# A change to a kernel

A Trainium2 kernel in Tile. Each change is traced through the code before it is run; then its result is given, and at the end why.

## The inputs

From the reference program:

~~~python
D_MODEL = 1024
BATCH = 1
SEQ = 256
DEPTH = 1
DEC_BATCH = 1
DEC_SEQ = 1024
PAST_LEN = 128
D_SSM = D_MODEL // 2
SSM_GROUP = 16
N_GROUPS = D_SSM // SSM_GROUP
STATE = 64
D_ATTN = D_MODEL // 2
N_HEADS = 4
HEAD_DIM = D_ATTN // (2 * N_HEADS)
Q_BLOCK = 128
ROPE_THETA = 10000.0
NORM_EPS = 1e-6
SUBLN_EPS = 1e-5
DT_MIN = 1e-3
DT_MAX = 1e-1
N_IN = 2 * D_SSM + 4 * D_ATTN + 2 * D_MODEL
kernel_name = "hybrid_s5_diffattn_gated_encoder"
_drawn_inputs = setup_inputs
def setup_inputs(seed: int = 0) -> dict:
    key = jax.random.key(seed)
    ks = jax.random.split(key, 24)
    f32 = jnp.float32
    nrm = lambda k, s: jax.random.normal(k, s, f32)
    n_idx = jnp.arange(STATE, dtype=f32)
    a_re = -0.5 + 0.01 * nrm(ks[4], (DEPTH, 2, N_GROUPS, STATE))
    a_im = jnp.pi * n_idx + 0.01 * nrm(ks[5], (DEPTH, 2, N_GROUPS, STATE))
    log_dt = jax.random.uniform(ks[6], (DEPTH, 2, N_GROUPS), f32,
                                math.log(DT_MIN), math.log(DT_MAX))
    b_scale = (2.0 * SSM_GROUP) ** -0.5
    c_scale = (2.0 * STATE) ** -0.5
    return {
        "x_prompt": nrm(ks[0], (BATCH, SEQ, D_MODEL)),
        "x_sample": nrm(ks[1], (DEC_BATCH, DEC_SEQ, D_MODEL)),
        "norm_g": 1.0 + 0.01 * nrm(ks[2], (DEPTH, D_MODEL)),
        "w_in": nrm(ks[3], (DEPTH, D_MODEL, N_IN)) * D_MODEL ** -0.5,
        "ssm_a_re": a_re,
        "ssm_a_im": a_im,
        "ssm_log_dt": log_dt,
        "ssm_b_re": nrm(ks[7], (DEPTH, 2, N_GROUPS, STATE, SSM_GROUP)) * b_scale,
        "ssm_b_im": nrm(ks[8], (DEPTH, 2, N_GROUPS, STATE, SSM_GROUP)) * b_scale,
        "ssm_c_re": nrm(ks[9], (DEPTH, 2, N_GROUPS, SSM_GROUP, STATE)) * c_scale,
        "ssm_c_im": nrm(ks[10], (DEPTH, 2, N_GROUPS, SSM_GROUP, STATE)) * c_scale,
        "ssm_d": nrm(ks[11], (DEPTH, D_SSM)),
        "w_glu": nrm(ks[12], (DEPTH, D_SSM, D_SSM)) * D_SSM ** -0.5,
        "b_glu": 0.01 * nrm(ks[13], (DEPTH, D_SSM)),
        "lambda_q1": 0.1 * nrm(ks[14], (DEPTH, HEAD_DIM)),
        "lambda_k1": 0.1 * nrm(ks[15], (DEPTH, HEAD_DIM)),
        "lambda_q2": 0.1 * nrm(ks[16], (DEPTH, HEAD_DIM)),
        "lambda_k2": 0.1 * nrm(ks[17], (DEPTH, HEAD_DIM)),
        "subln_g": 1.0 + 0.01 * nrm(ks[18], (DEPTH, 2 * HEAD_DIM)),
        "w_branch": nrm(ks[19], (DEPTH, 2, D_SSM, D_MODEL)) * D_SSM ** -0.5,
        "w_out": nrm(ks[20], (DEPTH, D_MODEL, D_MODEL)) * D_MODEL ** -0.5,
        "final_g": 1.0 + 0.01 * nrm(ks[21], (D_MODEL,)),
    }
def setup_inputs(seed=0):
    import zlib
    import numpy as np
    out = dict(_drawn_inputs(seed))
    spreads = {}
    factors = {'norm_g': 8.0,
     'ssm_a_re': 64.0,
     'ssm_a_im': 46.264,
     'ssm_log_dt': 46.976,
     'ssm_b_re': 64.0,
     'ssm_b_im': 64.0,
     'ssm_c_re': 64.0,
     'ssm_c_im': 64.0,
     'b_glu': 64.0,
     'lambda_q1': 8.0,
     'subln_g': 55.551,
     'final_g': 30.255}
    for name, (base, spread) in spreads.items():
        noise = np.random.default_rng([zlib.crc32(name.encode()), seed]).standard_normal(out[name].shape)
        drawn = base * np.exp(spread * noise) if base else spread * noise
        out[name] = __import__('jax').numpy.asarray(drawn.astype(out[name].dtype))
    for name, factor in factors.items():
        out[name] = (out[name] * factor).astype(out[name].dtype)
    return out
~~~

## The kernel

This version passes the check below. Parts that the changes do not touch are left out, as marked.

~~~python
import math
from contextlib import ExitStack
import numpy as np
import concourse.bass as bass
import concourse.tile as tile
from concourse import mybir
from concourse.masks import make_identity
from concourse._compat import with_exitstack
F32 = mybir.dt.float32
F32R = mybir.dt.float32r
I32 = mybir.dt.int32
AF = mybir.ActivationFunctionType
ALU = mybir.AluOpType
AX = mybir.AxisListType
PSUM = bass.MemoryType.PSUM
D = 1024
KD = 8
DH = 512
LL = 1024
LS = 256
NT = LL + LS
T = 8
JL = LL // T
JS = LS // T
J = JL + JS
NG = 32
GC = 16
NH = 4
HD = 64
EPS = 1e-6
SUB_EPS = 1e-5
LAM_INIT = 0.8 - 0.6 * math.exp(0.0)
CHUNKS = ((0, 512), (512, 512), (1024, 256))
MAGIC = 12582912.0
O_XS, O_ZS, O_Q, O_K, O_V, O_ZA, O_GS, O_GA = 0, 512, 1024, 1536, 2048, 2560, 3072, 4096
def exp_accurate(nc, eng, pool, out, x, tag):
    shape = list(x.shape)
    w = lambda s, dt=F32: pool.tile(shape, dt, tag=f"{tag}{s}", name=f"{tag}{s}")
# ... lines 39 to 57 left out
def sincos_accurate(nc, eng, pool, c_out, s_out, th, tag):
    shape = list(th.shape)
    w = lambda s: pool.tile(shape, F32, tag=f"{tag}{s}", name=f"{tag}{s}")
# ... lines 61 to 90 left out
def cmul(eng, o_re, o_im, a_re, a_im, b_re, b_im, t, u):
    eng.tensor_tensor(t, a_im, b_im, op=ALU.mult)
    eng.tensor_tensor(u, a_im, b_re, op=ALU.mult)
    eng.tensor_tensor(o_im, a_re, b_im, op=ALU.mult)
    eng.tensor_tensor(o_im, o_im, u, op=ALU.add)
    eng.tensor_tensor(u, a_re, b_re, op=ALU.mult)
    eng.tensor_tensor(o_re, u, t, op=ALU.subtract)
def bc(ap, axis, n):
    shape = list(ap.shape)
    shape.insert(axis, n)
    return ap.unsqueeze(axis).broadcast_to(shape)
# ... lines 102 to 107 left out
):
    nc = tc.nc
    V, G, A, PE, SP = nc.vector, nc.gpsimd, nc.scalar, nc.tensor, nc.sync
    w_in_v = w_in[0].rearrange("(k p) n -> p k n", p=128)
    def dram(shape, dtype, name):
        return tc.dram_tile(shape, dtype, name=name)
    xs_d = [dram([T, 128, J], F32, f"xs_d{i}") for i in range(4)]
    gy_d = [dram([T, 128, J], F32, f"gy_d{i}") for i in range(4)]
    zs_d = [dram([128, NT], F32, f"zs_d{i}") for i in range(4)]
    za_d = [dram([128, NT], F32, f"za_d{i}") for i in range(4)]
    gs_d = [dram([128, NT], F32, f"gs_d{i}") for i in range(8)]
    ga_d = [dram([128, NT], F32, f"ga_d{i}") for i in range(8)]
# ... lines 120 to 123 left out
    ya_d = [dram([128, NT], F32, f"ya_d{i}") for i in range(NH)]
    NPB = NG // 2
# ... lines 126 to 129 left out
    cp = ctx.enter_context(tc.tile_pool(name="const", bufs=1))
    wp = ctx.enter_context(tc.tile_pool(name="wp", bufs=2))
    ps_mm = ctx.enter_context(tc.tile_pool(name="ps_mm", bufs=1, space=PSUM))
    ps_tr = ctx.enter_context(tc.tile_pool(name="ps_tr", bufs=2, space=PSUM))
    ident = cp.tile([128, 128], F32, name="ident")
    make_identity(nc, ident)
    ones_e = cp.tile([128, 128], F32, name="ones_e")
    G.memset(ones_e, 1.0 / 128.0)
    eps_sub = cp.tile([128, 1], F32, name="eps_sub")
    G.memset(eps_sub, SUB_EPS)
    mhalf = cp.tile([128, 1], F32, name="mhalf")
    G.memset(mhalf, -0.5)
    nlam = cp.tile([128, 1], F32, name="nlam")
    r8 = cp.tile([128, NG], F32, name="r8")
    dcol = cp.tile([128, NG], F32, name="dcol")
    rmask = cp.tile([128, J], F32, name="rmask")
    mm_extra = []
    mm_cnt = [0]
    def mm_bank():
        mm_cnt[0] += 1
        pool = mm_extra[0] if mm_extra and mm_cnt[0] % 2 else ps_mm
        t = pool.tile([128, 512], F32, tag="mm", name="mm")
        return t
    def tr_bank():
        t = ps_tr.tile([128, 512], F32, tag="tr", name="tr")
        return t
    def rstd_newton(pool, out, ss, n, eps, tag):
        m = pool.tile([128, 1], F32, tag=f"{tag}m", name=f"{tag}m")
        l = pool.tile([128, 1], F32, tag=f"{tag}l", name=f"{tag}l")
        V.tensor_scalar(m, ss, 1.0 / n, eps, op0=ALU.mult, op1=ALU.add)
        G.tensor_tensor(l, m, mhalf, op=ALU.pow)
        V.tensor_tensor(m, m, l, op=ALU.mult)
        V.tensor_tensor(m, m, l, op=ALU.mult)
        V.tensor_scalar(m, m, -0.5, 1.5, op0=ALU.mult, op1=ALU.add)
        V.tensor_tensor(out, m, l, op=ALU.mult)
    def x_rows(i):
        if i < 8:
            return [(slice(0, 128), x_sample[0].rearrange("(j t) d -> t j d", t=T)[i])]
        v = x_prompt[0].rearrange("(j t) d -> t j d", t=T)
        return [(slice(32 * t, 32 * t + 32), v[4 * (i - 8) + t]) for t in range(4)]
    def y_rows(i):
        if i < 8:
            return [(slice(0, 128), y_sample[0].rearrange("(j t) d -> t j d", t=T)[i])]
        v = y_prompt[0].rearrange("(j t) d -> t j d", t=T)
        return [(slice(32 * t, 32 * t + 32), v[4 * (i - 8) + t]) for t in range(4)]
    hp_ctx = ExitStack()
    hp = hp_ctx.enter_context(tc.tile_pool(name="hT", bufs=1, side="right"))
    hTh = hp.tile([128, KD, NT], F32R, name="hTh")
    hTl = hp.tile([128, KD, NT], F32R, name="hTl")
    def w_stage(col, q=None):
        st = wp.tile([128, KD, 128], F32, tag="wst", name="wst")
        (q or SP).dma_start(st, w_in_v[:, :, col:col + 128])
        return st
    extra = []
    w_cnt = [0]
    def w_pair_tiles():
        pool = wp
        w_cnt[0] += 1
        if extra and w_cnt[0] % 3 == 0:
            pool = extra[0]
        h = pool.tile([128, KD, 128], F32R, tag="wh", name="wh")
        l = pool.tile([128, KD, 128], F32R, tag="wl", name="wl")
        return h, l
    def w_split(st, e=V):
        h, l = w_pair_tiles()
        A.copy(h, st)
        e.tensor_tensor(l, st, h, op=ALU.subtract)
        return h, l
    def proj_chunk(wh, wl, c0, n):
        ps = mm_bank()
        for k in range(KD):
            PE.matmul(ps[:, :n], wh[:, k, :], hTh[:, k, c0:c0 + n], start=(k == 0), stop=False)
            PE.matmul(ps[:, :n], wh[:, k, :], hTl[:, k, c0:c0 + n], start=False, stop=False)
            PE.matmul(ps[:, :n], wl[:, k, :], hTh[:, k, c0:c0 + n], start=False, stop=(k == KD - 1))
        return ps
    prep_ctx = ExitStack()
    pp = prep_ctx.enter_context(tc.tile_pool(name="prep", bufs=1, side="right"))
    def prep_gen():
# ... lines 208 to 210 left out
        hmask = pp.tile([128, 2], F32, name="hmask")
# ... lines 212 to 214 left out
        are = pp.tile([128, NG], F32, name="are")
        aim = pp.tile([128, NG], F32, name="aim")
        dt = pp.tile([128, NG], F32, name="dt")
        an = pp.tile([NG, 2, 128], F32, name="an")
        for i, src in enumerate((a_re, a_im)):
            for n in range(2):
                SP.dma_start(an[:, i, n * 64:(n + 1) * 64], src[0, n])
        dn = pp.tile([NG, T, GC], F32, name="dn")
# ... lines 223 to 225 left out
        Br = pp.tile([128, NG, GC], F32, name="Br")
        Bi = pp.tile([128, NG, GC], F32, name="Bi")
        for t_, src in ((Br, b_re), (Bi, b_im)):
            for n in range(2):
                SP.dma_start(t_[n * 64:(n + 1) * 64], src[0, n].rearrange("g p c -> p g c"))
        cn = [pp.tile([128, 4, 128], F32, tag=t_, name="cn") for t_ in ("Tlr", "Tli")]
        for i, src in enumerate((c_re, c_im)):
# ... lines 233 to 235 left out
        lam4 = pp.tile([128, 4, HD], F32, name="lam4")
        for i, src in enumerate((lq1, lk1, lq2, lk2)):
            SP.dma_start(lam4[:, i, :], src[0:1].broadcast_to([128, HD]))
        ps = tr_bank()
# ... lines 240 to 245 left out
        Cr = pp.tile([128, NG, GC], F32, name="Cr")
        Ci = pp.tile([128, NG, GC], F32, name="Ci")
        for i, dst in enumerate((Cr, Ci)):
# ... lines 249 to 253 left out
        sc = lambda nme: pp.tile([128, NG], F32, tag=nme, name=nme)
        ls = pp.tile([128, 2], F32, name="ls")
# ... lines 256 to 258 left out
        le = pp.tile([128, 2], F32, name="le")
        exp_accurate(nc, V, pp, le, ls, "xl")
        G.tensor_tensor(nlam, le[:, 1:2], le[:, 0:1], op=ALU.subtract)
        G.tensor_scalar(nlam, nlam, LAM_INIT, None, op0=ALU.subtract)
# ... lines 263 to 266 left out
        G.tensor_tensor(er, are, dt, op=ALU.mult)
        G.tensor_tensor(th, aim, dt, op=ALU.mult)
# ... lines 269 to 272 left out
        Pr = pp.tile([128, 9, NG], F32, name="Pr")
        Pi = pp.tile([128, 9, NG], F32, name="Pi")
# ... lines 275 to 278 left out
        pt = pp.tile([128, 4, NG], F32, name="pt")
        pu = pp.tile([128, 4, NG], F32, name="pu")
# ... lines 281 to 284 left out
        G.tensor_tensor(r8, mag, mag, op=ALU.mult)
        G.tensor_tensor(r8, r8, r8, op=ALU.mult)
        G.tensor_tensor(r8, r8, r8, op=ALU.mult)
# ... lines 288 to 291 left out
        G.tensor_tensor(rc, are, are, op=ALU.mult)
        G.tensor_tensor(t1, aim, aim, op=ALU.mult)
        G.tensor_tensor(rc, rc, t1, op=ALU.add)
        V.reciprocal(rc, rc)
        G.tensor_tensor(Gr, nr, are, op=ALU.mult)
        G.tensor_tensor(t1, Pi[:, 1, :], aim, op=ALU.mult)
        G.tensor_tensor(Gr, Gr, t1, op=ALU.add)
        G.tensor_tensor(Gr, Gr, rc, op=ALU.mult)
        G.tensor_tensor(Gi, Pi[:, 1, :], are, op=ALU.mult)
        G.tensor_tensor(t1, nr, aim, op=ALU.mult)
        G.tensor_tensor(Gi, Gi, t1, op=ALU.subtract)
        G.tensor_tensor(Gi, Gi, rc, op=ALU.mult)
# ... lines 304 to 315 left out
        Tlr = pp.tile([128, NG, 16], F32, tag="Tlr", name="Tlr")
        Tli = pp.tile([128, NG, 16], F32, tag="Tli", name="Tli")
        Thr = pp.tile([128, NG, 10], F32, name="Thr")
        Thi = pp.tile([128, NG, 10], F32, name="Thi")
        bt = pp.tile([128, NG, 8], F32, name="bt")
        bu = pp.tile([128, NG, 8], F32, name="bu")
# ... lines 322 to 335 left out
        PBr = pp.tile([128, T, NG], F32, name="PBr")
        PBi = pp.tile([128, T, NG], F32, name="PBi")
        PCr = pp.tile([128, T, NG], F32, name="PCr")
        PCi = pp.tile([128, T, NG], F32, name="PCi")
# ... lines 340 to 344 left out
        Fr = pp.tile([128, T, NG], F32, name="Fr")
        Fi = pp.tile([128, T, NG], F32, name="Fi")
        ft = pp.tile([128, T, NG], F32, name="ft")
        fu = pp.tile([128, T, NG], F32, name="fu")
        cmul(G, Fr, Fi, PBr, PBi, bc(Hr, 1, T), bc(Hi, 1, T), ft, fu)
        yield "loop"
        qq = prep_ctx.enter_context(tc.tile_pool(name="prepl", bufs=1, side="right"))
        by_g = lambda ap, g2: ap.rearrange("p t g -> p g t")[:, g2]
        for pb in range(NPB):
            gs = slice(2 * pb, 2 * pb + 2)
            Bb = qq.tile([128, 2, 48], F32, tag="Bb", name="Bb", bufs=2)
            s1 = qq.tile([128, 2, 16], F32, tag="s1", name="s1")
            s2 = qq.tile([128, 2, 16], F32, tag="s2", name="s2")
# ... lines 358 to 360 left out
            Bm = qq.tile([128, 2, 2, 48], F32, tag="Bm", name="Bm", bufs=2)
            for n in range(2):
                G.tensor_scalar(Bm[:, n], Bb, hmask[:, n:n + 1], None, op0=ALU.mult)
            Cn = qq.tile([128, 2, 16], F32, tag="Cn", name="Cn", bufs=2)
            G.tensor_scalar(Cn, Ci[:, gs], -1.0, None, op0=ALU.mult)
            wbp = qq.tile([128, 2, 2, T, GC], F32, tag="wbp", name="wbp")
            e1 = qq.tile([128, 2, T, GC], F32, tag="e1", name="e1")
            e2 = qq.tile([128, 2, T, GC], F32, tag="e2", name="e2")
# ... lines 369 to 375 left out
            wbt = qq.tile([128, 512], F32, tag="wbt", name="wbt")
# ... lines 377 to 379 left out
            wc = qq.tile([128, 2, 2, T, GC], F32, tag="wc", name="wc", bufs=2)
            d1 = qq.tile([128, 2, T, GC], F32, tag="d1", name="d1")
            d2 = qq.tile([128, 2, T, GC], F32, tag="d2", name="d2")
# ... lines 383 to 405 left out
            kt = qq.tile([64, 240], F32, tag="kt", name="kt", bufs=2)
# ... lines 407 to 410 left out
            tt = qq.tile([128, 2, 2, J], F32, tag="tt", name="tt")
            h1 = qq.tile([128, 2, J], F32, tag="h1", name="h1")
            h2 = qq.tile([128, 2, J], F32, tag="h2", name="h2")
# ... lines 414 to 420 left out
    def step_prep(n=1, loop=True):
        for _ in range(n):
            if in_loop[0] and not loop:
                return
            if next(prep, None) == "loop":
                in_loop[0] = True
    mm_ctx = ExitStack()
    mm_extra.append(mm_ctx.enter_context(tc.tile_pool(name="ps_mx", bufs=1, space=PSUM)))
    with ExitStack() as p0:
        xp = p0.enter_context(tc.tile_pool(name="xp", bufs=2))
        vp = p0.enter_context(tc.tile_pool(name="vp", bufs=1))
        Wvh = vp.tile([128, KD, DH], F32R, name="Wvh")
        Wvl = vp.tile([128, KD, DH], F32R, name="Wvl")
        gB = vp.tile([128, D], F32, name="gB")
        xt = {}
        def load_x(i):
            t = xp.tile([128, D], F32, tag="x", name="x", bufs=2)
            for rs, src in x_rows(i):
                SP.dma_start(t[rs], src)
            xt[i] = t
        def norm_x(i):
            t = xt.pop(i)
            xn = xp.tile([128, D], F32, tag="xn", name="xn", bufs=1)
            ss = xp.tile([128, 1], F32, tag="ss", name="ss")
            r = xp.tile([128, 1], F32, tag="r", name="r")
# ... lines 446 to 470 left out
        for i in range(10):
# ... lines 472 to 481 left out
            vh = xp.tile([128, DH], F32R, tag="vh", name="vh", bufs=1)
            vl = xp.tile([128, DH], F32R, tag="vl", name="vl", bufs=1)
# ... lines 484 to 488 left out
    with ExitStack() as p1:
        rp = p1.enter_context(tc.tile_pool(name="rp", bufs=1))
        extra.append(rp)
        cosT = rp.tile([128, NT], F32, name="cosT")
        sinT = rp.tile([128, NT], F32, name="sinT")
# ... lines 494 to 496 left out
        for ft in range(4):
# ... lines 498 to 500 left out
            for c0, n in CHUNKS:
                ps = proj_chunk(wh, wl, c0, n)
                xo = rp.tile([128, 512], F32, tag="xo", name="xo", bufs=2)
# ... lines 504 to 510 left out
        def pair_split(col):
            lh, ll_ = w_pair_tiles()
            hh, hl = w_pair_tiles()
            for b in range(2):
                st = w_stage(col + b * 128)
                sv = st.rearrange("p k (t f d) -> p k t f d", t=2, f=2)
                for f, (h, l) in enumerate(((lh, ll_), (hh, hl))):
                    hv = h[:, :, b * 64:(b + 1) * 64].rearrange("p k (t d) -> p k t d", t=2)
                    lv = l[:, :, b * 64:(b + 1) * 64].rearrange("p k (t d) -> p k t d", t=2)
                    A.copy(hv, sv[:, :, :, f, :])
                    V.tensor_tensor(lv, sv[:, :, :, f, :], hv, op=ALU.subtract)
            return (lh, ll_), (hh, hl)
        for base, dst in ((O_Q, q_d), (O_K, k_d)):
            for pr in range(2):
                lo_w, hi_w = pair_split(base + pr * 256)
                for c0, n in CHUNKS:
                    m = [rp.tile([128, 512], F32, tag=f"m{x}", name=f"m{x}") for x in range(4)]
# ... lines 528 to 537 left out
                    for f, src in ((0, m[0]), (1, m[3])):
                        oh = rp.tile([128, 512], F32R, tag=f"oh{f}", name=f"oh{f}")
                        ol = rp.tile([128, 512], F32R, tag=f"ol{f}", name=f"ol{f}")
# ... lines 541 to 553 left out
    def filler_gen():
        ws = [w_split(w_stage(tiles[0][1], A), G), w_split(w_stage(tiles[1][1], A), G)]
        for i, (dst, _) in enumerate(tiles):
            wh, wl = ws.pop(0)
            for ci, (c0, n) in enumerate(CHUNKS):
                ps = proj_chunk(wh, wl, c0, n)
                zo = wp.tile([128, 512], F32, tag="zo", name="zo")
# ... lines 561 to 567 left out
    def fill(n):
        for _ in range(n):
            next(filler, None)
    with ExitStack() as p2:
        sp_ = p2.enter_context(tc.tile_pool(name="s5", bufs=1))
        ps_b = p2.enter_context(tc.tile_pool(name="ps_b", bufs=1, space=PSUM))
        NB = 4
        NBLK = NG // NB
        U = {}
        M = {}
        Y = {}
        def load_u(q):
            u = sp_.tile([128, 8, J], F32, tag="U", name="U", bufs=2)
            for t in range(T):
                SP.dma_start(u[t * 16:(t + 1) * 16], xs_d[q][t].rearrange("(g c) j -> c g j", c=GC))
            mt = sp_.tile([128, 8, 128], F32, tag="mt", name="mt", bufs=2)
            for t in range(T):
                SP.dma_start(mt[t * 16:(t + 1) * 16],
                             kt_d[q][:, :, (7 - t) * 16:(7 - t) * 16 + 128].rearrange("g c w -> c g w"))
            M[q] = mt
            U[q] = u
        def load_blk(b):
            tb = sp_.tile([128, 2, NB, J], F32, tag="tb", name="tb", bufs=2)
            wb = sp_.tile([128, 2, NB, 128], F32, tag="wb", name="wb")
            wc = sp_.tile([128, 2, NB, 128], F32, tag="wcm", name="wcm", bufs=2)
            for h in range(2):
                pb = 2 * b + h
                gsl = slice(2 * h, 2 * h + 2)
                SP.dma_start(wb[:, :, gsl], wb_d[pb])
                SP.dma_start(tb[:, :, gsl], tt_d[pb])
                SP.dma_start(wc[:, :, gsl], wc_d[pb])
            return tb, wb, wc
        load_u(0)
        blk = load_blk(0)
        for b in range(NBLK):
            q, gb = b // 2, (b % 2) * NB
            if b % 2 == 0:
                Y[q] = sp_.tile([128, 8, J], F32, tag="Y", name="Y", bufs=1)
# ... lines 606 to 609 left out
            rt = sp_.tile([128, NB, J], F32, tag="rt", name="rt")
            G.tensor_tensor(rt, bc(rmask, 1, NB), bc(r8[:, b * NB:(b + 1) * NB], 2, J), op=ALU.mult)
            bm = sp_.tile([128, 2, NB, J], F32, tag="bm", name="bm", bufs=2)
            for h in range(NB // 2):
                pr_ = ps_b.tile([128, 2, J], F32, tag="pr", name="pr")
                pi_ = ps_b.tile([128, 2, J], F32, tag="pi", name="pi")
# ... lines 616 to 618 left out
                t1 = sp_.tile([128, 2, J], F32, tag="t1", name="t1")
                t2 = sp_.tile([128, 2, J], F32, tag="t2", name="t2")
# ... lines 621 to 630 left out
            for r in range(2):
                zz = sp_.tile([128, n + 2], F32, tag=f"z{r}", name=f"z{r}")
# ... lines 633 to 641 left out
            e = sp_.tile([128, 2, NB, J], F32, tag="e", name="e")
            f1 = sp_.tile([128, NB, J], F32, tag="f1", name="f1")
            f2 = sp_.tile([128, NB, J], F32, tag="f2", name="f2")
# ... lines 645 to 652 left out
            for h in range(NB // 2):
                py = ps_b.tile([128, 2, J], F32, tag="py", name="py", bufs=2)
# ... lines 655 to 663 left out
            if b % 2 == 1:
                g1 = sp_.tile([128, 8, J], F32, tag="g1", name="g1")
# ... lines 666 to 672 left out
    with ExitStack() as p3:
        ap = p3.enter_context(tc.tile_pool(name="att", bufs=1))
        ps_s = p3.enter_context(tc.tile_pool(name="ps_s", bufs=1, space=PSUM))
        grp = [None]
        def tile3(tag):
            t = ap.tile([128, 768], F32, tag=tag, name=tag)
            return t
        def load_head(h):
            qs, kh, kl = [], [], []
            pr, cb = h // 2, (h % 2) * 2
            for t in range(2):
                a_ = ap.tile([128, NT], F32R, tag=f"q{t}", name=f"q{t}")
                SP.dma_start(a_.bitcast(F32), q_d[pr][cb + t].rearrange("s d n -> (s d) n"))
                qs.append(a_)
                for hl, lst in ((0, kh), (1, kl)):
                    a_ = ap.tile([128, NT], F32R, tag=f"k{hl}{t}", name=f"k{hl}{t}")
# ... lines 689 to 691 left out
            vh = ap.tile([128, 10, 128], F32R, tag="vh", name="vh")
            vl = ap.tile([128, 10, 128], F32R, tag="vl", name="vl")
# ... lines 694 to 696 left out
        def unit_scores(hd, qt):
# ... lines 698 to 700 left out
            sm = ap.tile([128, 2], F32, tag="sm", name="sm", bufs=2)
            for t in range(2):
                S = ps_s.tile([128, LL], F32, tag=f"S{t}", name=f"S{t}")
# ... lines 704 to 708 left out
                mx = ap.tile([128, 1], F32, tag=f"mx{t}", name=f"mx{t}", bufs=2)
                V.tensor_reduce(mx, S[:, :nk], axis=AX.X, op=ALU.max)
                V.tensor_scalar(mx, mx, -1.0 / math.sqrt(HD), None, op0=ALU.mult)
                p = ap.tile([128, LL], F32, tag=f"p{t}", name=f"p{t}", bufs=2 - t)
# ... lines 713 to 715 left out
            rs = ap.tile([128, 2], F32, tag="rs", name="rs", bufs=2)
# ... lines 717 to 721 left out
        def unit_transpose(w, wTh, wTl, qi, nk):
            for hf in range(0, nk // 128, 4):
                m = min(4, nk // 128 - hf)
                ps = tr_bank()
                for s in range(m):
                    kt = hf + s
                    PE.transpose(ps[:, s * 128:(s + 1) * 128], w[:, kt * 128:(kt + 1) * 128], ident)
                pv = ps[:, :m * 128].rearrange("p (k n) -> p k n", n=128)
                sl = (slice(None), slice(hf, hf + m), slice(qi * 128, qi * 128 + 128))
                A.copy(wTh[sl], pv)
                V.tensor_tensor(wTl[sl], pv, wTh[sl], op=ALU.subtract)
        def pair_out(h, hd, pi, wTh, wTl):
            vh, vl = hd[3:]
            kt0, nkt = (0, 8) if pi < 4 else (8, 2)
            ps = ps_s.tile([128, 512], F32, tag="pv", name="pv")
            for kt in range(nkt):
                PE.matmul(ps[:, :256], vh[:, kt0 + kt], wTh[:, kt], start=(kt == 0), stop=False)
                PE.matmul(ps[:, :256], vl[:, kt0 + kt], wTh[:, kt], start=False, stop=False)
                PE.matmul(ps[:, :256], vh[:, kt0 + kt], wTl[:, kt], start=False, stop=(kt == nkt - 1))
            if pi in (0, 3):
                grp[0] = (tile3("ya"), tile3("ms"))
            ya = grp[0][0]
            o = (pi % 3) * 256
            sq = ap.tile([128, 256], F32, tag="sq", name="sq")
            A.copy(ya[:, o:o + 256], ps[:, :256])
            A.activation(sq, ps[:, :256], AF.Square)
            return sq, grp[0]
        def pair_norm(h, pi, sq, g_):
            ps = tr_bank()
            ya, ms = g_
            o = (pi % 3) * 256
            PE.matmul(ps[:, :256], ones_e, sq, start=True, stop=True)
            A.activation(ms[:, o:o + 256], ps[:, :256], AF.Identity, bias=eps_sub)
            if pi not in (2, 4):
                return
            n = o + 256
            rr = tile3("rr")
            A.activation(rr[:, :n], ms[:, :n], AF.Ln)
            A.activation(rr[:, :n], rr[:, :n], AF.Exp, scale=-0.5)
            for c in range(0, n, 256):
                sl = slice(c, c + 256)
                G.tensor_tensor(ms[:, sl], ms[:, sl], rr[:, sl], op=ALU.mult)
                G.tensor_tensor(ms[:, sl], ms[:, sl], rr[:, sl], op=ALU.mult)
                G.tensor_scalar(ms[:, sl], ms[:, sl], -0.5, 1.5, op0=ALU.mult, op1=ALU.add)
                G.tensor_tensor(ms[:, sl], ms[:, sl], rr[:, sl], op=ALU.mult)
                G.tensor_tensor(ya[:, sl], ya[:, sl], ms[:, sl], op=ALU.mult)
            b0 = 0 if pi == 2 else 768
            SP.dma_start(ya_d[h][:, b0:b0 + n], ya[:, :n])
        pend_norm = None
        for h in range(NH):
            hd = load_head(h)
            for pi in range(5):
                nk = LL if pi < 4 else LS
                wTh = ap.tile([128, 8, 256], F32R, tag="wTh", name="wTh", bufs=2)
                wTl = ap.tile([128, 8, 256], F32R, tag="wTl", name="wTl", bufs=2)
# ... lines 777 to 785 left out
    fill(100)
    hp_ctx.close()
    with ExitStack() as p4:
        mp = p4.enter_context(tc.tile_pool(name="mrg", bufs=1))
        ps_x = p4.enter_context(tc.tile_pool(name="ps_x", bufs=5, space=PSUM))
        w_glu_v = w_glu[0].rearrange("(k p) n -> p k n", p=128)
        w_br_v = [w_branch[0, i].rearrange("(k p) n -> p k n", p=128) for i in range(2)]
        w_out_v = w_out[0].rearrange("(k p) n -> p k n", p=128)
        GT = 640
        HB = 320
        subg = mp.tile([128, 1], F32, name="subg")
        bglu = mp.tile([128, 4], F32, name="bglu")
        finB = mp.tile([128, D], F32, name="finB")
        SP.dma_start(subg, subln_g[0].unsqueeze(1))
        SP.dma_start(bglu, b_glu[0].rearrange("(f p) -> p f", p=128))
        SP.dma_start(finB, final_g.unsqueeze(0).broadcast_to([128, D]))
        V.tensor_scalar(subg, subg, 1.0 - LAM_INIT, None, op0=ALU.mult)
        def xbank():
            t = ps_x.tile([128, 512], F32, tag="xb", name="xb")
            return t
        def split_into(h, l, src):
            A.copy(h, src)
            V.tensor_tensor(l, src, h, op=ALU.subtract)
        def mm3(ps, n, pairs):
            last = len(pairs) - 1
            for i, (sh, sl, mh, ml) in enumerate(pairs):
                PE.matmul(ps[:, :n], sh, mh, start=(i == 0), stop=False)
                PE.matmul(ps[:, :n], sh, ml, start=False, stop=False)
                PE.matmul(ps[:, :n], sl, mh, start=False, stop=(i == last))
        def load_wq(view, c0, n, kk):
            h = mp.tile([128, 8 * 256], F32R, tag="wqh", name="wqh", bufs=2)
            l = mp.tile([128, 8 * 256], F32R, tag="wql", name="wql", bufs=2)
            hv = h.rearrange("p (k n) -> p k n", k=kk)
            lv = l.rearrange("p (k n) -> p k n", k=kk)
            step = 1024 // kk
            for o in range(0, n, step):
                st = wp.tile([128, 1024], F32, tag="wst", name="wst")
                sv = st.rearrange("p (k n) -> p k n", k=kk)
                SP.dma_start(sv, view[:, :, c0 + o:c0 + o + step])
                split_into(hv[:, :, o:o + step], lv[:, :, o:o + step], sv)
            return hv, lv
        def load_wb(f):
            h = wp.tile([128, 2, 4, 128], F32R, tag="wh", name="wh")
            l = wp.tile([128, 2, 4, 128], F32R, tag="wl", name="wl")
            st = wp.tile([128, 2, 4, 128], F32, tag="wst", name="wst")
            for i in range(2):
                SP.dma_start(st[:, i], w_br_v[i][:, :, f * 128:(f + 1) * 128])
            split_into(h, l, st)
            return h, l
        def tmp(tag, bufs=1):
            t = mp.tile([128, GT], F32, tag=tag, name=tag, bufs=bufs)
            return t
        for grp in range(2):
            t0 = grp * GT
            tk = slice(t0, t0 + GT)
            mh = mp.tile([128, 8, GT], F32R, tag="mh", name="mh")
            ml = mp.tile([128, 8, GT], F32R, tag="ml", name="ml")
            ysh = mp.tile([128, 4, GT], F32R, tag="ysh", name="ysh")
            ysl = mp.tile([128, 4, GT], F32R, tag="ysl", name="ysl")
            yah = mp.tile([128, 4, GT], F32R, tag="yah", name="yah")
            yal = mp.tile([128, 4, GT], F32R, tag="yal", name="yal")
            gh, gl = load_wq(w_glu_v, 0, DH, 4)
            gy = mp.tile([128, 4, GT], F32, tag="gy", name="gy")
            for k in range(4):
                if grp == 0:
                    SP.dma_start(gy[:, k].rearrange("p (t j) -> p t j", j=JL),
                                 gy_d[k][0:5, :, 0:JL].rearrange("t p j -> p t j"))
                else:
                    SP.dma_start(gy[:, k, 0:3 * JL].rearrange("p (t j) -> p t j", j=JL),
                                 gy_d[k][5:8, :, 0:JL].rearrange("t p j -> p t j"))
                    SP.dma_start(gy[:, k, 3 * JL:GT].rearrange("p (t j) -> p t j", j=JS),
                                 gy_d[k][:, :, JL:J].rearrange("t p j -> p t j"))
                split_into(mh[:, k], ml[:, k], gy[:, k])
            for f in range(4):
                zt = tmp("zt", 2)
                SP.dma_start(zt, zs_d[f][:, tk])
                sg = tmp("sg")
                A.activation(sg, zt, AF.Sigmoid)
                G.tensor_tensor(zt, zt, sg, op=ALU.mult)
                V.tensor_tensor(gy[:, f], gy[:, f], zt, op=ALU.mult)
                fs = slice(f * 128, f * 128 + 128)
                s_ = tmp("s_")
                for c in range(2):
                    cs_ = slice(c * HB, (c + 1) * HB)
                    ps = xbank()
                    mm3(ps, HB, [(gh[:, k, fs], gl[:, k, fs], mh[:, k, cs_], ml[:, k, cs_]) for k in range(4)])
                    A.activation(s_[:, cs_], ps[:, :HB], AF.Sigmoid, bias=bglu[:, f:f + 1])
                V.tensor_tensor(gy[:, f], gy[:, f], s_, op=ALU.mult)
                split_into(ysh[:, f], ysl[:, f], gy[:, f])
            for f in range(4):
                zt = tmp("zt", 2)
                SP.dma_start(zt, za_d[f][:, tk])
                yt = tmp("yt", 2)
                SP.dma_start(yt, ya_d[f][:, tk])
                sg = tmp("sg")
                A.activation(sg, zt, AF.Sigmoid)
                G.tensor_tensor(zt, zt, sg, op=ALU.mult)
                V.scalar_tensor_tensor(yt, yt, subg[:, 0:1], zt, op0=ALU.mult, op1=ALU.mult)
                split_into(yah[:, f], yal[:, f], yt)
            wb = load_wb(0)
            for f in range(8):
                bh, bl = wb
                if f < 7:
                    wb = load_wb(f + 1)
                s1, s2 = tmp("zt", 2), tmp("yt", 2)
                SP.dma_start(s1, gs_d[f][:, tk])
                SP.dma_start(s2, ga_d[f][:, tk])
                A.activation(s1, s1, AF.Sigmoid)
                A.activation(s2, s2, AF.Sigmoid)
                for c in range(2):
                    cs_ = slice(c * HB, (c + 1) * HB)
                    p1_, p2_ = xbank(), xbank()
                    mm3(p1_, HB, [(bh[:, 0, k], bl[:, 0, k], ysh[:, k, cs_], ysl[:, k, cs_]) for k in range(4)])
                    mm3(p2_, HB, [(bh[:, 1, k], bl[:, 1, k], yah[:, k, cs_], yal[:, k, cs_]) for k in range(4)])
                    V.tensor_tensor(s1[:, cs_], p1_[:, :HB], s1[:, cs_], op=ALU.mult)
                    V.tensor_tensor(s2[:, cs_], p2_[:, :HB], s2[:, cs_], op=ALU.mult)
                V.tensor_tensor(s1, s1, s2, op=ALU.add)
                split_into(mh[:, f], ml[:, f], s1)
            ot = []
            for i in range(5):
                o_ = mp.tile([128, D], F32, tag=f"o{i}", name=f"o{i}")
                for rs, src in x_rows(grp * 5 + i):
                    SP.dma_start(o_[rs], src)
                ot.append(o_)
            for qd in range(4):
                oh_, ol_ = load_wq(w_out_v, qd * 256, 256, 8)
                for i in range(5):
                    ps = xbank()
                    ts_ = slice(i * 128, i * 128 + 128)
                    for k in range(8):
                        PE.matmul(ps[:, :256], mh[:, k, ts_], oh_[:, k], start=(k == 0), stop=False)
                        PE.matmul(ps[:, :256], mh[:, k, ts_], ol_[:, k], start=False, stop=False)
                        PE.matmul(ps[:, :256], ml[:, k, ts_], oh_[:, k], start=False, stop=(k == 7))
                    oq = ot[i][:, qd * 256:(qd + 1) * 256]
                    V.tensor_tensor(oq, ps[:, :256], oq, op=ALU.add)
                    if qd == 3:
                        jk = mp.tile([128, D], F32, tag="jk", name="jk")
                        ss = mp.tile([128, 1], F32, tag="ss", name="ss", bufs=2)
                        r = mp.tile([128, 1], F32, tag="r", name="r", bufs=2)
                        A.activation(jk, ot[i], AF.Square, accum_out=ss)
                        rstd_newton(mp, r, ss, D, EPS, "n")
                        V.scalar_tensor_tensor(ot[i], ot[i], r[:, 0:1], finB, op0=ALU.mult, op1=ALU.mult)
                        for rs, dst in y_rows(grp * 5 + i):
                            SP.dma_start(dst, ot[i][rs])
_INS = ['x_prompt', 'x_sample', 'norm_g', 'w_in', 'ssm_a_re', 'ssm_a_im', 'ssm_log_dt', 'ssm_b_re', 'ssm_b_im',
        'ssm_c_re', 'ssm_c_im', 'ssm_d', 'w_glu', 'b_glu', 'lambda_q1', 'lambda_k1', 'lambda_q2', 'lambda_k2',
        'subln_g', 'w_branch', 'w_out', 'final_g']
_OUTS = [((1, LS, D), 'float32'), ((1, LL, D), 'float32')]
def rotary_tables():
    half = HD // 2
    inv = (1.0 / (np.float32(10000.0) ** (np.arange(half, dtype=np.float32) * np.float32(2.0) / np.float32(HD)))).astype(np.float32)
    pos = np.concatenate([np.arange(LL).reshape(JL, T).T.reshape(-1), np.arange(LS).reshape(JS, T).T.reshape(-1)])
    ang = (pos.astype(np.float32)[None, :] * inv[:, None]).astype(np.float32)
    c = np.tile(np.cos(ang), (4, 1)).astype(np.float32)
    s = np.tile(np.sin(ang), (4, 1)).astype(np.float32)
    return np.ascontiguousarray(c), np.ascontiguousarray(s)
def kernel(**inputs):
# ... lines 943 to 948 left out
    for name, a in named:
        arrays[f"in_{name}_dram"] = a
        args.append(nc.dram_tensor(f"in_{name}_dram", a.shape, mybir.dt.from_np(a.dtype), kind="ExternalInput").ap())
    for i, (shape, dtype) in enumerate(_OUTS):
        dt = mybir.dt.from_np(np.dtype(dtype))
        args.append(nc.dram_tensor(f"out_{i}_dram", shape, dt, kind="ExternalOutput").ap())
# ... lines 955 to 959 left out
~~~

## The check

Each version is built for the chip and then run in the instruction-level simulator with its race detector on. The run must end, and the outputs must be finite and agree with the reference within bounds. A version can fail by a data race, a semaphore race, a deadlock, NaN or inf, wrong values, a read of memory that it has not written, or a refusal by the build. The simulator fills memory that was never written with NaN and refuses most reads of bytes that still belong to an earlier tile. Tile gives a tile its slot at its first write; tiles of one tag take their slots in the order in which the code first writes them, while other ready work may be reordered; a deadlock over slots is found when the kernel is built. The race detector takes semaphore waits and drains, with what follows from them, as order. Queue order serves between TensorE's matmuls and transposes, except in the row-tile case below; on another engine it does not order a compute instruction's write after an earlier compute instruction's read, whatever the distance. It also counts as data races, when nothing orders them, two engines on one PSUM bank and 32-partition quadrant, reads included; two matmuls from different row tiles of one tiling mode into one bank and quadrant; and two Pool instructions in which different Q7 cores both read or both write the same 16 partitions, the cores being counted from each operand's start partition. A wait on an engine's compute instruction covers its earlier compute instructions. Most reads of SBUF or PSUM bytes last written under another tensor's name are refused, padding included.

## Change 1, to the kernel above

~~~diff
--- before.py
+++ after.py
@@ -783,150 +783,164 @@
                 sq, g_ = pair_out(h, hd, pi, wTh, wTl)
                 pend_norm = (h, pi, sq, g_)
         pair_norm(*pend_norm)
+    p4 = ctx.enter_context(ExitStack())
+    ea = p4.enter_context(tc.tile_pool(name="ea", bufs=1))
+    ps_x = p4.enter_context(tc.tile_pool(name="ps_x", bufs=5, space=PSUM))
+    w_glu_v = w_glu[0].rearrange("(k p) n -> p k n", p=128)
+    w_br_v = [w_branch[0, i].rearrange("(k p) n -> p k n", p=128) for i in range(2)]
+    w_out_v = w_out[0].rearrange("(k p) n -> p k n", p=128)
+    GT = 640
+    HB = 320
+    subg = ea.tile([128, 1], F32, name="subg")
+    bglu = ea.tile([128, 4], F32, name="bglu")
+    SP.dma_start(subg, subln_g[0].unsqueeze(1))
+    SP.dma_start(bglu, b_glu[0].rearrange("(f p) -> p f", p=128))
+    V.tensor_scalar(subg, subg, 1.0 - LAM_INIT, None, op0=ALU.mult)
+    def xbank():
+        t = ps_x.tile([128, 512], F32, tag="xb", name="xb")
+        return t
+    def split_into(h, l, src):
+        A.copy(h, src)
+        V.tensor_tensor(l, src, h, op=ALU.subtract)
+    def mm3(ps, n, pairs):
+        last = len(pairs) - 1
+        for i, (sh, sl, mh_, ml_) in enumerate(pairs):
+            PE.matmul(ps[:, :n], sh, mh_, start=(i == 0), stop=False)
+            PE.matmul(ps[:, :n], sh, ml_, start=False, stop=False)
+            PE.matmul(ps[:, :n], sl, mh_, start=False, stop=(i == last))
+    def load_wq(view, c0, n, kk):
+        h = ea.tile([128, 8 * 256], F32R, tag="wqh", name="wqh", bufs=2)
+        l = ea.tile([128, 8 * 256], F32R, tag="wql", name="wql", bufs=2)
+        hv = h.rearrange("p (k n) -> p k n", k=kk)
+        lv = l.rearrange("p (k n) -> p k n", k=kk)
+        step = 1024 // kk
+        for o in range(0, n, step):
+            st = wp.tile([128, 1024], F32, tag="wst", name="wst")
+            sv = st.rearrange("p (k n) -> p k n", k=kk)
+            SP.dma_start(sv, view[:, :, c0 + o:c0 + o + step])
+            split_into(hv[:, :, o:o + step], lv[:, :, o:o + step], sv)
+        return hv, lv
+    def load_wb(f):
+        h = wp.tile([128, 2, 4, 128], F32R, tag="wh", name="wh")
+        l = wp.tile([128, 2, 4, 128], F32R, tag="wl", name="wl")
+        st = wp.tile([128, 2, 4, 128], F32, tag="wst", name="wst")
+        for i in range(2):
+            SP.dma_start(st[:, i], w_br_v[i][:, :, f * 128:(f + 1) * 128])
+        split_into(h, l, st)
+        return h, l
+    def tmp(tag, bufs=1):
+        t = ea.tile([128, GT], F32, tag=tag, name=tag, bufs=bufs)
+        return t
+    def grp4(tag):
+        t = ea.tile([128, 4, GT], F32R, tag=tag, name=tag)
+        return t
+    def glu_stage(grp):
+        t0 = grp * GT
+        tk = slice(t0, t0 + GT)
+        ysh, ysl = grp4("ysh"), grp4("ysl")
+        gyh, gyl = grp4("yah"), grp4("yal")
+        gh, gl = load_wq(w_glu_v, 0, DH, 4)
+        gy = ea.tile([128, 4, GT], F32, tag="gy", name="gy")
+        for k in range(4):
+            if grp == 0:
+                SP.dma_start(gy[:, k].rearrange("p (t j) -> p t j", j=JL),
+                             gy_d[k][0:5, :, 0:JL].rearrange("t p j -> p t j"))
+            else:
+                SP.dma_start(gy[:, k, 0:3 * JL].rearrange("p (t j) -> p t j", j=JL),
+                             gy_d[k][5:8, :, 0:JL].rearrange("t p j -> p t j"))
+                SP.dma_start(gy[:, k, 3 * JL:GT].rearrange("p (t j) -> p t j", j=JS),
+                             gy_d[k][:, :, JL:J].rearrange("t p j -> p t j"))
+            split_into(gyh[:, k], gyl[:, k], gy[:, k])
+        for f in range(4):
+            zt = tmp("zt", 2)
+            SP.dma_start(zt, zs_d[f][:, tk])
+            sg = tmp("sg")
+            A.activation(sg, zt, AF.Sigmoid)
+            G.tensor_tensor(zt, zt, sg, op=ALU.mult)
+            V.tensor_tensor(gy[:, f], gy[:, f], zt, op=ALU.mult)
+            fs = slice(f * 128, f * 128 + 128)
+            s_ = tmp("s_")
+            for c in range(2):
+                cs_ = slice(c * HB, (c + 1) * HB)
+                ps = xbank()
+                mm3(ps, HB, [(gh[:, k, fs], gl[:, k, fs], gyh[:, k, cs_], gyl[:, k, cs_]) for k in range(4)])
+                A.activation(s_[:, cs_], ps[:, :HB], AF.Sigmoid, bias=bglu[:, f:f + 1])
+            V.tensor_tensor(gy[:, f], gy[:, f], s_, op=ALU.mult)
+            split_into(ysh[:, f], ysl[:, f], gy[:, f])
+        return ysh, ysl
+    def ya_stage(grp):
+        tk = slice(grp * GT, grp * GT + GT)
+        yah, yal = grp4("yah"), grp4("yal")
+        for f in range(4):
+            zt = tmp("zt", 2)
+            SP.dma_start(zt, za_d[f][:, tk])
+            yt = tmp("yt", 2)
+            SP.dma_start(yt, ya_d[f][:, tk])
+            sg = tmp("sg")
+            A.activation(sg, zt, AF.Sigmoid)
+            G.tensor_tensor(zt, zt, sg, op=ALU.mult)
+            V.scalar_tensor_tensor(yt, yt, subg[:, 0:1], zt, op0=ALU.mult, op1=ALU.mult)
+            split_into(yah[:, f], yal[:, f], yt)
+        return yah, yal
+    fill(24)
+    sides = glu_stage(0) + ya_stage(0)
     fill(100)
     hp_ctx.close()
-    with ExitStack() as p4:
-        mp = p4.enter_context(tc.tile_pool(name="mrg", bufs=1))
-        ps_x = p4.enter_context(tc.tile_pool(name="ps_x", bufs=5, space=PSUM))
-        w_glu_v = w_glu[0].rearrange("(k p) n -> p k n", p=128)
-        w_br_v = [w_branch[0, i].rearrange("(k p) n -> p k n", p=128) for i in range(2)]
-        w_out_v = w_out[0].rearrange("(k p) n -> p k n", p=128)
-        GT = 640
-        HB = 320
-        subg = mp.tile([128, 1], F32, name="subg")
-        bglu = mp.tile([128, 4], F32, name="bglu")
-        finB = mp.tile([128, D], F32, name="finB")
-        SP.dma_start(subg, subln_g[0].unsqueeze(1))
-        SP.dma_start(bglu, b_glu[0].rearrange("(f p) -> p f", p=128))
-        SP.dma_start(finB, final_g.unsqueeze(0).broadcast_to([128, D]))
-        V.tensor_scalar(subg, subg, 1.0 - LAM_INIT, None, op0=ALU.mult)
-        def xbank():
-            t = ps_x.tile([128, 512], F32, tag="xb", name="xb")
-            return t
-        def split_into(h, l, src):
-            A.copy(h, src)
-            V.tensor_tensor(l, src, h, op=ALU.subtract)
-        def mm3(ps, n, pairs):
-            last = len(pairs) - 1
-            for i, (sh, sl, mh, ml) in enumerate(pairs):
-                PE.matmul(ps[:, :n], sh, mh, start=(i == 0), stop=False)
-                PE.matmul(ps[:, :n], sh, ml, start=False, stop=False)
-                PE.matmul(ps[:, :n], sl, mh, start=False, stop=(i == last))
-        def load_wq(view, c0, n, kk):
-            h = mp.tile([128, 8 * 256], F32R, tag="wqh", name="wqh", bufs=2)
-            l = mp.tile([128, 8 * 256], F32R, tag="wql", name="wql", bufs=2)
-            hv = h.rearrange("p (k n) -> p k n", k=kk)
-            lv = l.rearrange("p (k n) -> p k n", k=kk)
-            step = 1024 // kk
-            for o in range(0, n, step):
-                st = wp.tile([128, 1024], F32, tag="wst", name="wst")
-                sv = st.rearrange("p (k n) -> p k n", k=kk)
-                SP.dma_start(sv, view[:, :, c0 + o:c0 + o + step])
-                split_into(hv[:, :, o:o + step], lv[:, :, o:o + step], sv)
-            return hv, lv
-        def load_wb(f):
-            h = wp.tile([128, 2, 4, 128], F32R, tag="wh", name="wh")
-            l = wp.tile([128, 2, 4, 128], F32R, tag="wl", name="wl")
-            st = wp.tile([128, 2, 4, 128], F32, tag="wst", name="wst")
-            for i in range(2):
-                SP.dma_start(st[:, i], w_br_v[i][:, :, f * 128:(f + 1) * 128])
-            split_into(h, l, st)
-            return h, l
-        def tmp(tag, bufs=1):
-            t = mp.tile([128, GT], F32, tag=tag, name=tag, bufs=bufs)
-            return t
-        for grp in range(2):
-            t0 = grp * GT
-            tk = slice(t0, t0 + GT)
-            mh = mp.tile([128, 8, GT], F32R, tag="mh", name="mh")
-            ml = mp.tile([128, 8, GT], F32R, tag="ml", name="ml")
-            ysh = mp.tile([128, 4, GT], F32R, tag="ysh", name="ysh")
-            ysl = mp.tile([128, 4, GT], F32R, tag="ysl", name="ysl")
-            yah = mp.tile([128, 4, GT], F32R, tag="yah", name="yah")
-            yal = mp.tile([128, 4, GT], F32R, tag="yal", name="yal")
-            gh, gl = load_wq(w_glu_v, 0, DH, 4)
-            gy = mp.tile([128, 4, GT], F32, tag="gy", name="gy")
-            for k in range(4):
-                if grp == 0:
-                    SP.dma_start(gy[:, k].rearrange("p (t j) -> p t j", j=JL),
-                                 gy_d[k][0:5, :, 0:JL].rearrange("t p j -> p t j"))
-                else:
-                    SP.dma_start(gy[:, k, 0:3 * JL].rearrange("p (t j) -> p t j", j=JL),
-                                 gy_d[k][5:8, :, 0:JL].rearrange("t p j -> p t j"))
-                    SP.dma_start(gy[:, k, 3 * JL:GT].rearrange("p (t j) -> p t j", j=JS),
-                                 gy_d[k][:, :, JL:J].rearrange("t p j -> p t j"))
-                split_into(mh[:, k], ml[:, k], gy[:, k])
-            for f in range(4):
-                zt = tmp("zt", 2)
-                SP.dma_start(zt, zs_d[f][:, tk])
-                sg = tmp("sg")
-                A.activation(sg, zt, AF.Sigmoid)
-                G.tensor_tensor(zt, zt, sg, op=ALU.mult)
-                V.tensor_tensor(gy[:, f], gy[:, f], zt, op=ALU.mult)
-                fs = slice(f * 128, f * 128 + 128)
-                s_ = tmp("s_")
-                for c in range(2):
-                    cs_ = slice(c * HB, (c + 1) * HB)
-                    ps = xbank()
-                    mm3(ps, HB, [(gh[:, k, fs], gl[:, k, fs], mh[:, k, cs_], ml[:, k, cs_]) for k in range(4)])
-                    A.activation(s_[:, cs_], ps[:, :HB], AF.Sigmoid, bias=bglu[:, f:f + 1])
-                V.tensor_tensor(gy[:, f], gy[:, f], s_, op=ALU.mult)
-                split_into(ysh[:, f], ysl[:, f], gy[:, f])
-            for f in range(4):
-                zt = tmp("zt", 2)
-                SP.dma_start(zt, za_d[f][:, tk])
-                yt = tmp("yt", 2)
-                SP.dma_start(yt, ya_d[f][:, tk])
-                sg = tmp("sg")
-                A.activation(sg, zt, AF.Sigmoid)
-                G.tensor_tensor(zt, zt, sg, op=ALU.mult)
-                V.scalar_tensor_tensor(yt, yt, subg[:, 0:1], zt, op0=ALU.mult, op1=ALU.mult)
-                split_into(yah[:, f], yal[:, f], yt)
-            wb = load_wb(0)
-            for f in range(8):
-                bh, bl = wb
-                if f < 7:
-                    wb = load_wb(f + 1)
-                s1, s2 = tmp("zt", 2), tmp("yt", 2)
-                SP.dma_start(s1, gs_d[f][:, tk])
-                SP.dma_start(s2, ga_d[f][:, tk])
-                A.activation(s1, s1, AF.Sigmoid)
-                A.activation(s2, s2, AF.Sigmoid)
-                for c in range(2):
-                    cs_ = slice(c * HB, (c + 1) * HB)
-                    p1_, p2_ = xbank(), xbank()
-                    mm3(p1_, HB, [(bh[:, 0, k], bl[:, 0, k], ysh[:, k, cs_], ysl[:, k, cs_]) for k in range(4)])
-                    mm3(p2_, HB, [(bh[:, 1, k], bl[:, 1, k], yah[:, k, cs_], yal[:, k, cs_]) for k in range(4)])
-                    V.tensor_tensor(s1[:, cs_], p1_[:, :HB], s1[:, cs_], op=ALU.mult)
-                    V.tensor_tensor(s2[:, cs_], p2_[:, :HB], s2[:, cs_], op=ALU.mult)
-                V.tensor_tensor(s1, s1, s2, op=ALU.add)
-                split_into(mh[:, f], ml[:, f], s1)
-            ot = []
+    mp = p4.enter_context(tc.tile_pool(name="mrg", bufs=1, side="right"))
+    finB = mp.tile([128, D], F32, name="finB")
+    SP.dma_start(finB, final_g.unsqueeze(0).broadcast_to([128, D]))
+    for grp in range(2):
+        tk = slice(grp * GT, grp * GT + GT)
+        ysh, ysl, yah, yal = sides
+        mh = mp.tile([128, 8, GT], F32R, tag="mh", name="mh")
+        ml = mp.tile([128, 8, GT], F32R, tag="ml", name="ml")
+        wb = load_wb(0)
+        for f in range(8):
+            bh, bl = wb
+            if f < 7:
+                wb = load_wb(f + 1)
+            s1, s2 = tmp("zt", 2), tmp("yt", 2)
+            SP.dma_start(s1, gs_d[f][:, tk])
+            SP.dma_start(s2, ga_d[f][:, tk])
+            A.activation(s1, s1, AF.Sigmoid)
+            A.activation(s2, s2, AF.Sigmoid)
+            for c in range(2):
+                cs_ = slice(c * HB, (c + 1) * HB)
+                p1_, p2_ = xbank(), xbank()
+                mm3(p1_, HB, [(bh[:, 0, k], bl[:, 0, k], ysh[:, k, cs_], ysl[:, k, cs_]) for k in range(4)])
+                mm3(p2_, HB, [(bh[:, 1, k], bl[:, 1, k], yah[:, k, cs_], yal[:, k, cs_]) for k in range(4)])
+                V.tensor_tensor(s1[:, cs_], p1_[:, :HB], s1[:, cs_], op=ALU.mult)
+                V.tensor_tensor(s2[:, cs_], p2_[:, :HB], s2[:, cs_], op=ALU.mult)
+            V.tensor_tensor(s1, s1, s2, op=ALU.add)
+            split_into(mh[:, f], ml[:, f], s1)
+        if grp == 0:
+            sides = glu_stage(1) + ya_stage(1)
+        ot = []
+        for i in range(5):
+            o_ = mp.tile([128, D], F32, tag=f"o{i}", name=f"o{i}")
+            for rs, src in x_rows(grp * 5 + i):
+                SP.dma_start(o_[rs], src)
+            ot.append(o_)
+        for qd in range(4):
+            oh_, ol_ = load_wq(w_out_v, qd * 256, 256, 8)
             for i in range(5):
-                o_ = mp.tile([128, D], F32, tag=f"o{i}", name=f"o{i}")
-                for rs, src in x_rows(grp * 5 + i):
-                    SP.dma_start(o_[rs], src)
-                ot.append(o_)
-            for qd in range(4):
-                oh_, ol_ = load_wq(w_out_v, qd * 256, 256, 8)
-                for i in range(5):
-                    ps = xbank()
-                    ts_ = slice(i * 128, i * 128 + 128)
-                    for k in range(8):
-                        PE.matmul(ps[:, :256], mh[:, k, ts_], oh_[:, k], start=(k == 0), stop=False)
-                        PE.matmul(ps[:, :256], mh[:, k, ts_], ol_[:, k], start=False, stop=False)
-                        PE.matmul(ps[:, :256], ml[:, k, ts_], oh_[:, k], start=False, stop=(k == 7))
-                    oq = ot[i][:, qd * 256:(qd + 1) * 256]
-                    V.tensor_tensor(oq, ps[:, :256], oq, op=ALU.add)
-                    if qd == 3:
-                        jk = mp.tile([128, D], F32, tag="jk", name="jk")
-                        ss = mp.tile([128, 1], F32, tag="ss", name="ss", bufs=2)
-                        r = mp.tile([128, 1], F32, tag="r", name="r", bufs=2)
-                        A.activation(jk, ot[i], AF.Square, accum_out=ss)
-                        rstd_newton(mp, r, ss, D, EPS, "n")
-                        V.scalar_tensor_tensor(ot[i], ot[i], r[:, 0:1], finB, op0=ALU.mult, op1=ALU.mult)
-                        for rs, dst in y_rows(grp * 5 + i):
-                            SP.dma_start(dst, ot[i][rs])
+                ps = xbank()
+                ts_ = slice(i * 128, i * 128 + 128)
+                for k in range(8):
+                    PE.matmul(ps[:, :256], mh[:, k, ts_], oh_[:, k], start=(k == 0), stop=False)
+                    PE.matmul(ps[:, :256], mh[:, k, ts_], ol_[:, k], start=False, stop=False)
+                    PE.matmul(ps[:, :256], ml[:, k, ts_], oh_[:, k], start=False, stop=(k == 7))
+                oq = ot[i][:, qd * 256:(qd + 1) * 256]
+                V.tensor_tensor(oq, ps[:, :256], oq, op=ALU.add)
+                if qd == 3:
+                    jk = mp.tile([128, D], F32, tag="jk", name="jk")
+                    ss = mp.tile([128, 1], F32, tag="ss", name="ss", bufs=2)
+                    r = mp.tile([128, 1], F32, tag="r", name="r", bufs=2)
+                    A.activation(jk, ot[i], AF.Square, accum_out=ss)
+                    rstd_newton(mp, r, ss, D, EPS, "n")
+                    V.scalar_tensor_tensor(ot[i], ot[i], r[:, 0:1], finB, op0=ALU.mult, op1=ALU.mult)
+                    for rs, dst in y_rows(grp * 5 + i):
+                        SP.dma_start(dst, ot[i][rs])
 _INS = ['x_prompt', 'x_sample', 'norm_g', 'w_in', 'ssm_a_re', 'ssm_a_im', 'ssm_log_dt', 'ssm_b_re', 'ssm_b_im',
         'ssm_c_re', 'ssm_c_im', 'ssm_d', 'w_glu', 'b_glu', 'lambda_q1', 'lambda_k1', 'lambda_q2', 'lambda_k2',
         'subln_g', 'w_branch', 'w_out', 'final_g']
~~~

### Trace

1. Hunks.
 - `p4 = ctx.enter_context(ExitStack())`: pools `ea` (default side) and `ps_x` (5 banks) now open before `hp_ctx.close()`. Helpers are re-homed from `mp` to `ea`.
 - `glu_stage` and `ya_stage`: the old loops become functions. The gy splits go to tag "yah"/"yal" through `grp4` instead of `mh`/`ml`.
 - `fill(24)`, then `glu_stage(0) + ya_stage(0)`, then `fill(100)`, then close of `hp`.
 - `mp` opens with side="right" and holds `finB`, `mh`, `ml`, `o0..o4`, `jk` and the small tiles.
 - The merge loop uses `sides`. At grp 0, stages for grp 1 are emitted before the output projection.

2. SBUF while `hp` and `ea` are both live. This must be summed in bytes per partition, tiles padded to 32.
 - `cp`: 512+512 (ident, ones_e), 3*32, r8 128, dcol 128, rmask 160*4=640. Total 2016.
 - `wp`, bufs 2: wst 8192, wh 8192, wl 8192, zo 4096. Total 28672. `filler_gen` is partly left out; no other `wp` tag is printed.
 - `ea`: wqh 2*8192=16384, wql 16384, four `grp4` tiles of 4*640*4=10240 give 40960, gy 10240, zt 5120, yt 5120, sg 2560, s_ 2560, subg 32, bglu 32. Total 99392.
 - `hp`: 2*8*1280*4 = 81920.
 - Sum: 2016+28672+99392+81920 = 212000. Usable is about 208 KiB: 224 KiB less the 16 KiB descriptor scratch, per the Trainium skill's SBUF page. It fits with about 800 bytes left. That is tight, and a further unseen tag, in `wp` say, could break it.

3. Is the same limit contradicted by the passing code? The `att` pool's printed tiles are q 10240, k 20480, vh/vl 10240, p 8192+4096, wTh/wTl 32768, ya/ms/rr 9216, sq 1024, and sm, rs, mx at 256. That is 96512, and with 30688 and 81920 it gives 209120. So the passing version already holds at least that much, consistent with about 208 KiB.

4. SBUF after `hp` closes. `mp`: finB 4096, mh+ml 40960, o 20480, jk 4096, ss/r 128, nm/nl 64 = 69824. With 130080 on the left the sum is 199904, which fits.

5. Pool order. Does closing `hp` under an open `ea` break the stack? `hp` was opened with side="right" and `ea` is on the other side; the passing code also opens left pools after `hp` and closes them separately. `mp` is entered into `p4` last and therefore closes first; then `ps_x`, `ea`, and only then `ps_tr`, `ps_mm`, `wp`, `cp`, since `p4` is the last entry in `ctx`. LIFO holds.

6. PSUM. `ps_mm` 1, `ps_tr` 2, `ps_x` 5: 8 banks. In attention `ps_s` used S0 and S1 at 4096 B (two banks each) plus pv, 5 banks, so the extra `ps_mx` bank is already gone by then. `ps_s` closes with `p3`, before `ps_x`. Exactly 8.

7. Are zs_d and za_d written before the moved reads? The old reads stood after `fill(100)`, and there are 24 tiles (4+4+8+8), 72 chunks. `glu_stage(0)` reads `zs_d[f][:, 0:640]` for f 0..3 and `ya_stage(0)` reads `za_d`. The list `tiles` and the yields of `filler_gen` are left out. If each `next` is one chunk and zs, za come first, 24 steps are exactly 8 tiles times 3 chunks, so even with no earlier steps both arrays are complete. The printed `fill(n)` and the loop `for ci, (c0, n) in enumerate(CHUNKS)` fit that count. The printed lines do not contradict it, nor do they prove the order.

8. gy_d is written in `p2`; ya_d by `pair_norm(*pend_norm)`, the last of which precedes the hunk. gs_d and ga_d are read only after `fill(100)`. All are DRAM tiles, whose accesses carry tracked dependencies.

9. Does the paused filler hold slots that the stages need? Between fills, `ws` can hold two pairs in wh/wl. `glu_stage` calls `load_wq`, which takes only "wst" from `wp`, plus `ea` tags. Each printed filler weight is `w_split(w_stage(...))`, whose stage is consumed at once. So wst slots are free to rotate: write by DMA, read by A.copy and G or V, release. `load_wb`, which does need wh/wl, comes after `fill(100)`, when the filler's matmuls are all emitted. No cycle shows.

10. Tag "yah" with bufs=1 holds `gyh` first and then `yah`. In group 0, `gyh` is written for k 0..3, read by the `mm3` of f 0..3, and the second tile's first write is in `ya_stage`, after the last read in code. The reads need gh, gl, zt, sg, s_ and xb, none of which waits for the new yah. Between `grp4("yah")` in `glu_stage` and its first write no other yah is written, so order is consistent. yal likewise.

11. Group 1. `glu_stage(1)` writes gyh into the slot of group 0's `yah`. The last reader is the merge `mm3(p2_, ...)` at f=7, already emitted. `ysh` of group 1 is written after group 0's merge reads too. `sides` is unpacked at the top of each trip, so the group 0 handles are not used afterwards. `mh`/`ml` of group 0 live in `mp` and stay untouched by the new stages; the projection for group 0 reads them, and trip 1's `split_into(mh[:, 0], ...)` waits for those matmuls.

12. Rotating tags in the trip: zt/yt bufs 2. In merge f, s2 is consumed by the add into s1, and s1 by `split_into(mh[:, f], ...)`; at the next stage, zt is loaded afresh.

13. Coverage. Group 1's gy: 3*128 + 8*32 = 640, full. load_wq writes 4*512 = 2048 columns at kk=4 (step 256, two trips) and 8*256 at kk=8 (step 128, two trips). Both tile views are full, so no unwritten column is read. s_ gets columns 0..319 and 320..639.

14. Engines and names. Matmul operands remain F32R written by A.copy and V. G touches only zt and sg in SBUF; PSUM is read by A and V. Each accumulation has its own bank. `grp` as a parameter shadows the outer name; the later `for grp in range(2)` rebinding comes after every `pair_out`. `mm3`'s mh_, ml_ are used consistently. `finB` is loaded before qd==3. `subg` is scaled by V before `ya_stage`.

15. Reused bytes: `ea` lies over the old `att` region and `mp` over `hp`. First writes wait for the releases of those tiles, and filler reads of hTh/hTl are all emitted before `hp_ctx.close()`. Removed lines carried no manual waits.

16. Weighing. No fault is established. The riskiest new access is the read of `zs_d`/`za_d` after `fill(24)`, which the 8*3 count supports though the list order is unseen. The next is the margin of about 800 bytes, closed by the sum in step 2. The forecast is a pass, with the remaining doubt spread over the space and the unseen filler.

Verdict before the run: it passes the check (chance of passing: 77 in 100).

### Result

The version passed the check.

## Why change 1 passed

A near version produced NaN or inf:

~~~text
NonfiniteError: zs_d0_65 has 81920 nan elements, 100%
~~~

From that version to this one:

~~~diff
--- before.py
+++ after.py
@@ -883,4 +883,5 @@
             split_into(yah[:, f], yal[:, f], yt)
         return yah, yal
+    fill(24)
     sides = glu_stage(0) + ya_stage(0)
     fill(100)
~~~

The riskiest point is the moved read of `zs_d` and `za_d`. `sides = glu_stage(0) + ya_stage(0)` now stands before `fill(100)`, while the parent read both arrays after it. Tile draws dependencies from accesses already traced, so a DRAM read traced before its write is ordered ahead of that write and gets no data from it.

`fill(24)` puts the writes first. Its count equals 8 tiles times 3 chunks, the size of `zs_d` plus `za_d`; the tile order and the yields of `filler_gen` are not printed, so that one step is one chunk is likely rather than shown.

The near version lacks only that line. Its message names `zs_d0` with 81920 NaN elements, which is 128 by 640: the whole of the first read, `zs_d[0][:, 0:640]`. So nothing traced before `glu_stage(0)` had written those columns.

The deciding rule is the checker's, that memory never written holds NaN, together with the code's trace order. `gs_d` and `ga_d` are still read only after `fill(100)`.

The other close place is space: with `hp` and `ea` both open, the printed tiles take 212000 of about 212,800 bytes per partition.

On a chip. No chip run of this version is shown, and a pass in the simulator leaves that open.

The trace in hindsight. The forecast was right. Step 7 decided it: it set the moved reads against `fill(24)` and counted 8 times 3. It rested on the left-out `filler_gen`, and said so; the near run settles that `fill(24)` is needed, and the pass that it suffices. Step 9 also leaned on the left-out part of the filler; the build settles that no slot cycle arose. The sum of step 2 recounts correctly and the build accepted it. Step 14 is false in "G touches only zt and sg": `rstd_newton`, called at `qd == 3`, runs `G.tensor_tensor(l, m, mhalf, op=ALU.pow)`, so G also touches `l`, `m` and `mhalf`, all in SBUF.

To carry over. When reads of DRAM tiles move ahead of a generator that is drained in steps, count the steps traced before the first read and compare them with the chunks that fill those arrays, since a write traced later cannot supply the read.
